# A change to a kernel

A Trainium2 kernel in raw Bass. Each change is traced through the code before it is run; then its result is given, and at the end why.

## The inputs

From the reference program:

~~~python
D_MODEL = 1024
BATCH = 1
SEQ = 512
DEPTH = 4
N_MIXERS = 3
EPS = 1e-6
CHUNK = 128
A_WIDTH = 2 * D_MODEL
A_GROUPS = 8
A_GROUP_DIM = A_WIDTH // A_GROUPS
HEAD_DIM = 128
B_HEADS = D_MODEL // HEAD_DIM
B_PATTERNS = ((128, 1), (512, 4), (2048, 16))
N_B_GROUPS = len(B_PATTERNS)
B_WIDTH = B_HEADS * HEAD_DIM
B_IN_WIDTH = 3 * N_B_GROUPS * B_WIDTH + B_WIDTH
ROPE_DIM = HEAD_DIM // 4
ROPE_THETA = 500000.0
POOL_SIZES = (2, 4, 8, 16)
N_POOL = len(POOL_SIZES)
C_WIDTH = 2 * D_MODEL
C_GROUP = C_WIDTH // N_POOL
N_A = (DEPTH + 2) // 3
N_B = (DEPTH + 1) // 3
N_C = DEPTH // 3
DEPTH_2 = 2
CHUNK_2 = 64
Q_BLOCK = 128
RMS_EPS = 1e-6
LN_EPS = 1e-5
ROPE_FRACTION = 4
DIFF_HEADS = D_MODEL // 256
DIFF_HEAD_DIM = 64
DIFF_WIDTH = DIFF_HEADS * 2 * DIFF_HEAD_DIM
CONV_CHANNELS = D_MODEL - DIFF_WIDTH
CONV_WIDTH = 31
SSM_CHANNELS = D_MODEL // 4
SSM_GROUP = 16
SSM_GROUPS = SSM_CHANNELS // SSM_GROUP
SSM_STATE = 64
DT_MIN = 1e-3
DT_MAX = 1e-1
MLA_V_DIM = 128
def setup_inputs(seed=0):
    out = dict(first_inputs(seed))
    for name, value in second_inputs(seed + 1).items():
        if name != "x":
            out[name + "_2"] = value
    return out
def setup_inputs(seed=0):
    import zlib
    import numpy as np
    out = dict(_drawn_inputs(seed))
    spreads = {}
    factors = {'b_q_gain': 4.858,
     'b_k_gain': 4.257,
     'l0_mix_post_2': 4.047,
     'l0_lambda_q1_2': 8.0,
     'l0_subln_2': 4.998,
     'l0_conv_ln_g_2': 5.233,
     'l0_conv_ln_b_2': 4.889,
     'l0_ffn_pre_2': 3.865,
     'l0_ffn_post_2': 5.583,
     'l1_mix_pre_2': 4.817,
     'l1_mix_post_2': 22.075,
     'l1_a_re_2': 64.0,
     'l1_a_im_2': 22.632,
     'l1_log_dt_2': 25.36,
     'l1_b_re_2': 29.488,
     'l1_b_im_2': 34.072,
     'l1_c_re_2': 29.472,
     'l1_c_im_2': 32.184,
     'l1_b_glu_2': 64.0,
     'l1_q_norm_2': 8.0,
     'l1_kv_norm_2': 6.965,
     'l1_ffn_pre_2': 14.516,
     'l1_ffn_post_2': 31.478}
    for name, (base, spread) in spreads.items():
        noise = np.random.default_rng([zlib.crc32(name.encode()), seed]).standard_normal(out[name].shape)
        drawn = base * np.exp(spread * noise) if base else spread * noise
        out[name] = __import__('jax').numpy.asarray(drawn.astype(out[name].dtype))
    for name, factor in factors.items():
        out[name] = (out[name] * factor).astype(out[name].dtype)
    return out
~~~

## The kernel

This version passes the check below. Parts that the changes do not touch are left out, as marked.

~~~python
import math
from contextlib import ExitStack
import numpy as np
import concourse.bass as bass
from concourse import mybir
from concourse.alu_op_type import AluOpType as ALU
ACT = mybir.ActivationFunctionType
AXIS = mybir.AxisListType
F32 = mybir.dt.float32
F32R = mybir.dt.float32r
I32 = mybir.dt.int32
P = 128
T = 512
D = 1024
KD = D // P
# ... lines 16 to 18 left out
AHEAD = 3
# ... lines 20 to 32 left out
SSM_TILES = 8
# ... lines 34 to 69 left out
class Unit:
    def __init__(self, first, loop=None, per=0):
        assert per % SLOTS == 0
        self.first, self.loop, self.per = first, loop, per
        self.slot, self.raw = first % SLOTS, first % RAW_SLOTS
    def __add__(self, n):
        return Unit(self.first + n, self.loop, self.per)
    def count(self, n):
        return self.first + n if self.loop is None else self.loop * self.per + (self.first + n)
    def loads(self):
        v = 16 * (self.first // RAW_SLOTS + 1)
        return v if self.loop is None else self.loop * (16 * self.per // RAW_SLOTS) + v
def lin(base, loop, per):
    return base if loop is None else loop * per + base
NAMES = [n for n, _ in STAGES]
SANDWICHED = [n for n in NAMES if n in ("e", "f0", "o", "f1")]
# ... lines 86 to 89 left out
P_NO = {n: i for i, n in enumerate(SANDWICHED)}
R_PRE, R_POST = {}, {}
for _n in NAMES:
    R_PRE[_n] = len(R_PRE) + len(R_POST)
# ... lines 94 to 100 left out
SQUARED, GATHERED, SUMMED, ROOTED = norm_counts(8, 12), norm_counts(6, 9), norm_counts(2, 4), norm_counts(1, 2)
OUTS = {"a0": 2, "b": 1, "c": 4, "a1": 2, "e": 1, "f0": 3, "o": 1, "f1": 3}
Y_TILES = {"a0": 16, "b": 8, "c": 16, "a1": 16, "e": 8, "f0": 22, "o": 8, "f1": 22}
O_NO = {n: sum(OUTS[q] for q in NAMES[:i]) for i, n in enumerate(NAMES)}
# ... lines 105 to 108 left out
def build(nc, stream, x_in, params_in, const_in, tables_in, ssm_in, x_out):
# ... lines 110 to 113 left out
    def sem(name):
        return ctx.enter_context(nc.semaphore(name))
    with ctx:
# ... lines 117 to 126 left out
        table = sb("table", [P, 2176])
        root = sb("root", [P, T])
        rstd = sb("rstd", [P, T])
        full = sb("full", [P, 2, T])
        sq = sb("sq", [P, T])
        ssq = sb("ssq", [P, T])
        arena = sb("arena", [P, 12800])
        work = sb("work", [P, 2304])
# ... lines 135 to 138 left out
        ps = ctx.enter_context(nc.psum_tensor("ps", [P, 8, T], F32))
        def view(at, *shape):
            n = int(np.prod(shape))
            assert at + n <= 12800, (at, n)
            a = arena[:, at:at + n]
            if len(shape) == 1:
                return a
            letters = "abcd"[:len(shape)]
            sizes = {c: s for c, s in zip(letters[1:], shape[1:])}
            return a.rearrange(f"p ({' '.join(letters)}) -> p {' '.join(letters)}", **sizes)
# ... lines 149 to 158 left out
        norm_squared, norm_summed, norm_added = sem("norm_squared"), sem("norm_summed"), sem("norm_added")
# ... lines 160 to 164 left out
        out_free = sem("out_free")
        a_masked = sem("a_masked")
        post_scaled, post_added = sem("post_scaled"), sem("post_added")
# ... lines 168 to 190 left out
        e_sub_arg, e_sub_spread = sem("e_sub_arg"), sem("e_sub_spread")
        ssm_loaded, o_prep, o_prepared = sem("ssm_loaded"), sem("o_prep"), sem("o_prepared")
# ... lines 193 to 202 stand in the diff
        v_copied, v_squared, v_stats, v_root = sem("v_copied"), sem("v_squared"), sem("v_stats"), sem("v_root")
        a_vector, a_silu, mix_done = sem("a_vector"), sem("a_silu"), sem("mix_done")
        v_stats_r = sem("v_rstd")
        def split_high(act, u):
            if u.loop is None and u.first >= total:
                return
            act.wait_ge(weights_loaded[u.raw], u.loads())
            if u.first >= SLOTS:
                act.wait_ge(units_done, u.count(1 - SLOTS))
            nc.scalar.activation(w_high[:, u.slot], raw[:, u.raw], ACT.Copy).then_inc(weights_high, 1)
        def split_low(dve, u):
            if u.loop is None and u.first >= total:
                return
            dve.wait_ge(weights_high, u.count(1))
            nc.vector.tensor_tensor(w_low[:, u.slot], raw[:, u.raw], w_high[:, u.slot].bitcast(F32),
                                    ALU.subtract).then_inc(weights_low, 1)
        def product(pe, u, bank, high, low, ready=None, tiles=KD, mid=None, begun=0):
# ... lines 220 to 230 left out
        def norm_square(act, r, m, src):
            if m >= 3:
                act.wait_ge(norm_gathered, GATHERED[r] + m - 2)
            elif m == 0 and r > 0:
                act.wait_ge(norm_summed, SUMMED[r])
            target = root if m == 0 else (sq, ssq)[m % 2]
            nc.scalar.activation(target[:], src, ACT.Square).then_inc(norm_squared, 1)
        def half_square(act, r, q, hf, src):
            act.wait_ge(norm_gathered, GATHERED[r] + (2, 3, 4 + 3 * hf, 5 + 3 * hf)[q])
            nc.scalar.activation(half_of((sq, ssq)[q % 2][:], hf), src, ACT.Square).then_inc(norm_squared, 1)
        def norm_gather(pool, r):
            for m in range(1, KD - 1):
# ... lines 243 to 245 left out
                nc.gpsimd.tensor_tensor(root[:], root[:], (sq, ssq)[m % 2][:], ALU.add).then_inc(norm_gathered, 1)
        def half_gather(pool, r):
            for m in range(1, 4):
# ... lines 249 to 251 left out
                nc.gpsimd.tensor_tensor(root[:], root[:], (sq, ssq)[m % 2][:], ALU.add).then_inc(norm_gathered, 1)
# ... lines 253 to 263 left out
        def norm_sums(pe, r, classes=False):
# ... lines 265 to 267 left out
            column_sums(root, 0, classes).then_inc(norm_summed, 1)
            pe.wait_ge(norm_squared, SQUARED[r] + 8)
            column_sums(ssq, 1, classes).then_inc(norm_summed, 1)
        def half_sums(pe, r, hf):
            pe.wait_ge(norm_added, 2 * r)
            for n, (buffer, signal, value) in enumerate(((root, norm_gathered, GATHERED[r] + 6 + 3 * hf),
# ... lines 274 to 278 left out
                mm.then_inc(norm_summed, 1)
# ... lines 280 to 300 left out
        def norm_rstd(dve, r):
            dve.wait_ge(norm_summed, SUMMED[r] + 2)
# ... lines 303 to 311 left out
        def half_added(dve, r, hf):
            dve.wait_ge(norm_summed, SUMMED[r] + 2 * hf + 2)
# ... lines 314 to 319 left out
        def late_spread_of(pe, name, bank):
            norm_spread(pe, R_PRE[name], bank).then_inc(late_spread, 1)
        def late_keep(act, name, bank, target):
            act.wait_ge(late_spread, S_NO[name] + 1)
            nc.scalar.activation(target, ps[:, bank], ACT.Copy).then_inc(late_kept, 1)
# ... lines 325 to 336 left out
        def low_of(dve, name, k):
            xk, gain, high, low = h_tile(name, k)
            dve.wait_ge(h_high_done, H_AT[name] + k + 1)
            nc.vector.scalar_tensor_tensor(out=low, in0=xk, scalar=gain, in1=high.bitcast(F32), op0=ALU.mult,
                                           op1=ALU.subtract).then_inc(h_low_done, 1)
# ... lines 342 to 346 left out
        def half_low(dve, name, k, hf):
            xk, gain, high, low = h_tile(name, k)
            dve.wait_ge(h_high_done, H_AT[name] + KD * hf + k + 1)
            nc.vector.scalar_tensor_tensor(out=half_of(low, hf), in0=half_of(xk, hf), scalar=gain,
                                           in1=half_of(high, hf).bitcast(F32), op0=ALU.mult,
                                           op1=ALU.subtract).then_inc(h_low_done, 1)
# ... lines 353 to 359 left out
        def out_product(pe, o, first, y_base, tiles=KD, r=None, last=False, following=None):
            def body(loop, at):
                per = 4 if loop is not None else 0
                for j in range(4):
                    u = Unit(first + at + j, loop, per)
                    pe.wait_ge(out_free, lin(8 * o + at + j + 1, loop, per))
# ... lines 366 to 368 left out
        def out_split(act, o, first, target=None, r=None, last=False, following=None):
            def body(loop, at):
                for j in range(4):
                    split_high(act, Unit(first + at + j + AHEAD, loop, 4 if loop is not None else 0))
                    if r is not None:
                        act.wait_ge(out_free, 8 * o + at + j + 3)
# ... lines 375 to 378 left out
        def out_take(dve, o, first, target, fresh=False, r=None, classes=False, last=False, following=None):
            def body(loop, at):
                per = 4 if loop is not None else 0
                for j in range(4):
# ... lines 383 to 396 left out
                    ins.then_inc(out_free, 1)
# ... lines 398 to 416 left out
        def a_tensor(pe, a, t, first, o, y_base, r, last=False, following=None):
# ... lines 418 to 463 left out
        def a_scalar(act, a, t, first, o, y_base, r, last=False, following=None):
# ... lines 465 to 497 left out
        def a_vector_part(dve, name, a, t, first, o, y_base, r, last=False, following=None):
# ... lines 499 to 521 left out
            for half in range(2):
                start = first + 16 + 24 * half
                with dve.Fori(0, 4) as i:
                    for j in range(2):
# ... lines 526 to 549 left out
                        nc.vector.tensor_tensor(full[:, j], a_t2[:, j], a_sz[:, j], ALU.mult).then_inc(a_vector, 1)
                        dve.wait_ge(y_high_done, lin(y_base + m + 1, i, 2))
                        nc.vector.tensor_tensor(y_low[:, bass.ds(2 * i + j, 1)], full[:, j:j + 1],
                                                y_high[:, bass.ds(2 * i + j, 1)].bitcast(F32),
                                                ALU.subtract).then_inc(y_low_done, 1)
# ... lines 555 to 600 left out
        def b_tensor(pe, t, first, o, y_base, r, last=False, following=None):
# ... lines 602 to 635 left out
            pe.wait_ge(out_free, 8 * o + 2)
            for i in range(2):
# ... lines 638 to 643 left out
                for j, u in B_SLOTS:
                    unit = b_unit(first, i, j, u)
                    tile, s, tr, pv, kn = b_steps(j, u)
# ... lines 647 to 663 left out
                    if (i, j, u) == (0, 0, 0):
                        norm_spread(pe, R_PRE["b"], 7).then_inc(b_r_spread, 1)
# ... lines 666 to 729 left out
        def b_scalar(act, first, o, y_base, r, last=False, following=None):
            norm_root(act, R_PRE["b"])
            for i in range(2):
                for n in range(len(B_TAIL) * i, 4 * B_PATTERNS):
                    split_high(act, Unit(first + n + AHEAD, i, B_HALF))
                for j, u in B_SLOTS:
                    unit = b_unit(first, i, j, u)
                    tile, s, tr, pv, kn = b_steps(j, u)
# ... lines 738 to 789 left out
        def b_vector(dve, first, o, y_base, r, last=False, following=None):
# ... lines 791 to 795 left out
            for i in range(2):
# ... lines 797 to 824 left out
                for j, u in B_SLOTS:
                    unit = b_unit(first, i, j, u)
                    tile, s, tr, pv, kn = b_steps(j, u)
# ... lines 828 to 933 left out
        def tail_tensor(pe, name, o, first, y_base, tiles=KD, begun=0, banks=(6, 7, 6, 7)):
# ... lines 935 to 1003 left out
        def tail_scalar(act, name, o, first, target, split=0):
# ... lines 1005 to 1043 left out
        def tail_vector(dve, name, o, first, target, fresh, split=0, banks=(6, 7, 6, 7)):
            p, r, following = P_NO[name], R_POST[name], AFTER.get(name)
            done = 2 * KD * p
# ... lines 1047 to 1183 left out
        def c_scalar(act, first, o, y_base, r, following=None):
# ... lines 1185 to 1214 left out
        def c_vector(dve, first, o, y_base, following=None):
# ... lines 1216 to 1283 left out
        F_NAMES = ("f0", "f1")
# ... lines 1285 to 1289 left out
        def f_tensor(pe, f, t, first, o, y_base, r, last=False):
            at, done, name = first, 0, F_NAMES[f]
# ... lines 1292 to 1314 left out
        def f_scalar(act, f, first, o, y_base, r, last=False):
            at, done, name = first, 0, F_NAMES[f]
            norm_root(act, R_PRE[name])
            for q, tiles in enumerate(FF_GROUPS):
                def body(i):
                    for j in range(2):
# ... lines 1321 to 1331 left out
                        nc.scalar.activation(y_high[:, bass.ds(m, 1)], full[:, j:j + 1], ACT.Copy).then_inc(y_high_done, 1)
# ... lines 1333 to 1339 left out
        def f_vector(dve, f, first, o, y_base, r, last=False):
            at, done, name = first, 0, F_NAMES[f]
            norm_rstd(dve, R_PRE[name])
            for q, tiles in enumerate(FF_GROUPS):
                def body(i):
                    for j in range(2):
# ... lines 1346 to 1356 left out
                        dve.wait_ge(y_low_done, lin(y_base + done + j - 1, i, 2))
                        nc.vector.tensor_tensor(full[:, j], ps[:, 2 + j], rstd[:], ALU.mult).then_inc(f_up_taken, 1)
                        dve.wait_ge(f_up_taken, lin(n + 3, i, 2))
                        dve.wait_ge(f_silu, lin(n + 1, i, 2))
                        nc.vector.tensor_tensor(full[:, j], full[:, j], f_sz[:, j], ALU.mult).then_inc(f_full, 1)
                        dve.wait_ge(y_high_done, lin(y_base + done + j + 1, i, 2))
                        nc.vector.tensor_tensor(y_low[:, bass.ds(m, 1)], full[:, j:j + 1], y_high[:, bass.ds(m, 1)].bitcast(F32),
                                                ALU.subtract).then_inc(y_low_done, 1)
# ... lines 1365 to 1377 left out
        E_END_SLOT, E_SUM_SLOT, E_HEAD_SLOT = (27, 35, 43, 47), (28, 36, 45, 48), (29, 37, 46, 49)
# ... lines 1379 to 1439 left out
        def e_tensor(pe, t, first, o, y_base, r, last=False):
# ... lines 1441 to 1455 left out
            pe.wait_ge(out_free, 8 * o + 2)
            for slot in range(E_SLOTS):
                at, kind, n = e_unit(slot)
# ... lines 1459 to 1478 left out
                elif kind is not None:
                    bank, waits = e_bank(kind, n)
# ... lines 1481 to 1553 left out
                summed, norm = e_in(E_SUM_SLOT, slot), e_in(E_HEAD_SLOT, slot)
# ... lines 1555 to 1570 left out
                if norm is not None:
                    pe.wait_ge(e_sub_rstd, norm + 1)
# ... lines 1573 to 1588 left out
        def e_scalar(act, first, o, y_base, r, last=False):
            def high(k):
                act.wait_ge(e_y_full, k + 1)
                nc.scalar.activation(y_high[:, k], full[:, k % 2], ACT.Copy).then_inc(y_high_done, 1)
            act.wait_ge(e_lam_done, 2)
            nc.scalar.activation(e_lam, e_lsum, ACT.Exp).then_inc(e_lam_exp, 1)
            for slot in range(E_SLOTS):
                at, kind, n = e_unit(slot)
# ... lines 1597 to 1611 left out
                summed, norm = e_in(E_SUM_SLOT, slot), e_in(E_HEAD_SLOT, slot)
# ... lines 1613 to 1626 left out
                if end is not None:
# ... lines 1628 to 1630 left out
                    nc.scalar.activation(sq[:], ps[:, 7], ACT.Square).then_inc(e_o_copied, 1)
# ... lines 1632 to 1670 left out
        def e_vector(dve, first, o, y_base, r, last=False):
            dve.wait_ge(table_loaded, 16 * (TABLED.index("e") + 1))
            def low(k):
                dve.wait_ge(y_high_done, y_base + k + 1)
                nc.vector.tensor_tensor(y_low[:, k], full[:, k % 2], y_high[:, k].bitcast(F32),
                                        ALU.subtract).then_inc(y_low_done, 1)
# ... lines 1677 to 1685 left out
            nc.vector.tensor_tensor(e_lsum[:, 0:1], e_lam[:, 1:2], e_lam[:, 0:1], ALU.subtract).then_inc(e_lam_done, 1)
            dve.wait_ge(e_lam_done, 3)
            nc.vector.tensor_scalar(e_neglam, e_lsum[:, 0:1], -LAM_INIT, None, op0=ALU.add).then_inc(e_lam_done, 1)
            for slot in range(E_SLOTS):
                at, kind, n = e_unit(slot)
# ... lines 1691 to 1694 left out
                summed, norm, kept = e_in(E_SUM_SLOT, slot), e_in(E_HEAD_SLOT, slot), e_in(E_HEAD_SLOT, slot - 1)
# ... lines 1696 to 1711 left out
                if norm is not None:
                    dve.wait_ge(e_sub_root, norm + 1)
# ... lines 1714 to 1732 left out
                if n is not None:
# ... lines 1734 to 1737 left out
                    nc.vector.tensor_tensor(ssq[:], ps[:, n % 2], table[:, T:2 * T], ALU.mult).then_inc(e_turned, 1)
# ... lines 1739 to 1807 left out
                if norm is not None:
                    k = E_Y_HEAD[norm]
                    dve.wait_ge(e_sub_spread, norm + 1)
                    dve.wait_ge(e_o_copied, 2 * norm + 2)
                    if k >= 2:
                        dve.wait_ge(y_low_done, y_base + k - 1)
                    nc.vector.scalar_tensor_tensor(out=full[:, k % 2], in0=e_osb, scalar=par("subln"),
                                                   in1=ps[:, e_sub_bank(norm)], op0=ALU.mult, op1=ALU.mult).then_inc(e_y_full, 1)
                if slot == 41:
                    split_low(dve, Unit(first + len(E_PLAN) + AHEAD))
# ... lines 1818 to 1821 left out
        def e_gpsimd(pool):
            pool.wait_ge(table_loaded, 16 * (TABLED.index("e") + 1))
            for slot in range(E_SLOTS):
                n = e_rot_tile(slot)
                if n is not None:
# ... lines 1827 to 1838 stand in the diff
                if next_bu < SSM_TILES and at >= O_SSM * (next_bu - 1) + O_BANKS:
                    out += [("bu", next_bu)]
                    next_bu += 1
                if next_cy < SSM_TILES and at >= O_SSM * (next_cy + 1):
                    out += [("cy", next_cy)]
# ... lines 1844 to 1847 left out
                if n > 0 and at < O_SSM * SSM_TILES:
                    at = min(at + O_PER_STEP, O_SSM * SSM_TILES)
                    out += [("state", at)]
                if n == 2 * NBLK - 1:
                    out += [("uq", 2)]
# ... lines 1853 to 1860 left out
        POWERS, EA, EB = 9, 16, 32
        assert 2 ** POWERS == T and EA * EB == T
        o_kn = view(0, MLA_HEADS, T)
        o_yacc = view(0, KD, T)
        o_v = view(3072, NBLK, O_WIDE)
        o_kr = view(6144, T)
        o_q = view(6656, 2, 3, T)
        o_lat = view(6656, 3, T)
        o_us = view(9728, 2, T)
        o_e = view(10752, 2, 2, T)
        o_sg = o_e[:, 0]
# ... lines 1872 to 1880 stand in the diff
        o_col = table[:, 4 * T:4 * T + 24]
        o_max = o_col[:, 0:1]
        o_neg, o_sum, o_inv = ([o_col[:, 2 * n + q:2 * n + q + 1] for q in range(2)] for n in range(1, 4))
        o_roots2, o_rstds2 = ([o_col[:, 8 + 8 * n + 4 * q:12 + 8 * n + 4 * q] for q in range(2)] for n in range(2))
        o_mag, o_f, o_sin, o_cos = small[:, 0:8], small[:, 8:24], small[:, 24:96], small[:, 96:168]
        o_x72, o_k72 = view(12320, 72), view(12392, 72)
# ... lines 1887 to 1892 stand in the diff
        TURN_2 = float(np.round((TURN - TURN_1) * 2 ** 18) / 2 ** 18)
        TURN_3 = TURN - TURN_1 - TURN_2
# ... lines 1895 to 1909 left out
        def o_tensor(pe, t, first, o, y_base, r, last=False):
# ... lines 1911 to 1920 left out
            pe.wait_ge(out_free, 8 * o + 2)
            for event, n in O_EVENTS:
                if event == "head":
                    head_tensor(pe, "f0", "o", first, (0, 1, 2, 3))
# ... lines 1925 to 1927 left out
                if event == "bu":
# ... lines 1929 to 1932 left out
                    else:
                        pe.wait_ge(o_ssm, O_SSM * (n - 1) + O_BANKS)
                    rows = slice(32 * (n % 4), 32 * (n % 4) + 32)
                    for c in range(2):
                        mm = nc.tensor.matmul(ps[:, 2 + c], o_b[rows, n // 4, c], o_us[rows, n // 4], start=True,
                                              stop=True, tile_position=(32 * (n % 4), 0))
                    mm.then_inc(o_bu, 1)
                if event == "cy":
                    m = n
                    pe.wait_ge(o_ssm, O_SSM * (m + 1))
                    if m == 0:
                        pe.wait_ge(o_c_done, 6)
# ... lines 1945 to 1952 stand in the diff
                    pe.wait_ge(o_squared, 1 if n == 0 else 3)
                    tiles = (0,) if n == 0 else (1, 2)
# ... lines 1955 to 1959 left out
                if event == "norm":
# ... lines 1961 to 1969 left out
                if event == "kn":
# ... lines 1971 to 1991 left out
                if event == "uq":
# ... lines 1993 to 1995 left out
                    for m in range(3):
                        lin_n = O_Q_LIN[n] + m
                        wait_lin(lin_n)
                        if m == 0 and n > 0:
                            pe.wait_ge(o_turned, n + 1)
# ... lines 2001 to 2005 left out
                if event == "step":
                    s, w, tr, v, end = o_step(n)
                    if v is not None:
# ... lines 2009 to 2012 left out
                        if v == 0:
                            pe.wait_ge(o_turned, 1)
                        if b == 0 and h == 2:
                            pe.wait_ge(o_turned, 4)
# ... lines 2017 to 2026 left out
                    if s is not None:
                        h, b = divmod(s, NBLK)
                        q = o_q[:, h // 2 % 2]
                        pe.wait_ge(o_roped, h // 2 + 2)
# ... lines 2031 to 2050 left out
        def o_scalar(act, first, o, y_base, r, last=False):
            def copy(target, lin_n, wait, width=T):
                act.wait_ge(*wait)
                nc.scalar.activation(target, ps[:, o_bank(lin_n), 0:width], ACT.Copy).then_inc(o_lin, 1)
            act.dma_start(work[:, 512:1536], ssm_in).then_inc(ssm_loaded, 16)
            lin_small = 0
            for event, n in O_EVENTS:
                if event == "head":
# ... lines 2059 to 2073 stand in the diff
                    act.wait_ge(units_done, u.count(1))
                    if n == 4:
                        nc.scalar.activation(o_kn[:, n - 2], ps[:, o_bank(n)], ACT.Square).then_inc(o_squared, 1)
                    copy((o_lat[:, 2], o_kr)[n - 4], n, (units_done, u.count(1)))
                if event == "sum":
                    act.wait_ge(o_args, n + 1)
                    nc.scalar.activation(o_roots2[n], o_rstds2[n], ACT.Sqrt).then_inc(o_roots, 1)
                if event == "norm":
# ... lines 2082 to 2085 left out
                if event == "kn":
                    u = Unit(first + O_KN)
                    split_high(act, u + AHEAD)
# ... lines 2089 to 2127 left out
                        act.wait_ge(o_soft, O_SOFT * (s + 1))
                        nc.scalar.activation(o_p[:, s % 2, 0:width], ps[:, o_score_bank(s), 0:width], ACT.Exp,
                                             bias=o_neg[s % 2], scale=192 ** -0.5, accum_out=o_sum[s % 2]).then_inc(o_exp, 1)
# ... lines 2131 to 2139 stand in the diff
                    split_high(act, u + AHEAD)
                    act.wait_ge(units_done, u.count(1))
                    act.wait_ge(o_ssm, O_SSM * SSM_TILES)
                    for m in range(2):
                        nc.scalar.activation(o_sg[:, m], ps[:, 2 + m], ACT.Sigmoid, bias=par("glu_b", m)).then_inc(o_sig, 1)
                if event == "gate":
                    for m in range(2):
                        act.wait_ge(o_gated, m + 1)
                        nc.scalar.activation(y_high[:, O_Y_SSM + m], full[:, m], ACT.Copy).then_inc(y_high_done, 1)
            tail_scalar(act, "o", o, first + O_OUT, o_yacc)
        prepared = [0]
        def o_prepare(dve, part):
# ... lines 2152 to 2209 left out
            for part, (first, second, op) in enumerate(((a_re, a_im, ALU.add), (a_im, a_re, ALU.subtract))):
# ... lines 2211 to 2219 left out
        def o_vector(dve, first, o, y_base, r, last=False):
            def low(k, value):
                dve.wait_ge(y_high_done, y_base + k + 1)
# ... lines 2223 to 2233 stand in the diff
                dve.wait_ge(ssm_loaded, 16)
                wide = [P, SSM_TILES, 32]
                fr, fi = (f.unsqueeze(2).to_broadcast(wide) for f in (o_f[:, 0:8], o_f[:, 8:16]))
                w1, w2 = (o_w[:, 256 * c:256 * c + 256].rearrange("p (j h) -> p j h", j=SSM_TILES) for c in range(2))
                nc.vector.tensor_tensor(w1, o_c[:, 0], fi, ALU.mult).then_inc(o_c_done, 1)
                nc.vector.tensor_tensor(w2, o_c[:, 1], fi, ALU.mult).then_inc(o_c_done, 1)
                dve.wait_ge(o_c_done, 2)
                nc.vector.tensor_tensor(o_c[:, 0], o_c[:, 0], fr, ALU.mult).then_inc(o_c_done, 1)
                nc.vector.tensor_tensor(o_c[:, 1], o_c[:, 1], fr, ALU.mult).then_inc(o_c_done, 1)
                dve.wait_ge(o_c_done, 4)
                nc.vector.tensor_tensor(o_c[:, 0], o_c[:, 0], w2, ALU.subtract).then_inc(o_c_done, 1)
                nc.vector.scalar_tensor_tensor(out=o_c[:, 1], in0=o_c[:, 1], scalar=-1.0, in1=w1, op0=ALU.mult,
                                               op1=ALU.subtract).then_inc(o_c_done, 1)
                dve.wait_ge(o_c_done, 6)
            def op(j, out, a, b, op, wait):
                if O_SSM * j + wait > 0:
                    dve.wait_ge(o_ssm, O_SSM * j + wait)
                nc.vector.tensor_tensor(out, a, b, op).then_inc(o_ssm, 1)
            def state(start, end):
# ... lines 2253 to 2274 stand in the diff
                        dve.wait_ge(o_ssm, O_SSM * j + 6)
                        nc.vector.tensor_tensor_scan(o_s[:], mag, o_s[:], 0.0, ALU.mult, ALU.add).then_inc(o_ssm, 1)
# ... lines 2277 to 2293 stand in the diff
                    dve.wait_ge(o_scaled, n - 1)
                nc.vector.reciprocal(o_inv[n % 2], o_sum[n % 2]).then_inc(o_inverse, 1)
            at, step = 0, None
# ... lines 2297 to 2308 stand in the diff
                    state(at, at + 2)
                    if step is not None:
                        inverse(step)
                        step = None
                    state(at + 2, n)
                    at = n
                    dve.wait_ge(o_ssm, at)
                    if n == 8:
                        prepare_c()
                if event == "sum":
# ... lines 2319 to 2323 left out
                if event == "norm":
                    dve.wait_ge(o_lin, 6)
                    nc.vector.tensor_tensor(o_kr, o_kr, o_r, ALU.mult).then_inc(o_us_scaled, 1)
                    def latent_low(m):
                        dve.wait_ge(o_n_high, m + 1)
                        nc.vector.tensor_tensor(h_low[:, (2, 0, 1)[m]], o_lat[:, m], h_high[:, (2, 0, 1)[m]].bitcast(F32),
                                                ALU.subtract).then_inc(o_n_low, 1)
# ... lines 2331 to 2338 left out
                    latent_low(2)
                    rope(0, ps[:, 7], o_kr)
# ... lines 2341 to 2347 stand in the diff
                    if step is not None:
                        inverse(step)
# ... lines 2350 to 2363 left out
                if event == "take":
                    dve.wait_ge(o_cy, 4 * n + 4)
                    nc.vector.scalar_tensor_tensor(out=o_us[:, n], in0=o_us[:, n], scalar=par("d_skip", n), in1=ps[:, 4],
# ... lines 2367 to 2373 stand in the diff
                    for m in range(2):
                        dve.wait_ge(o_sig, m + 1)
                        dve.wait_ge(o_cy, SSM_TILES)
                        nc.vector.tensor_tensor(full[:, m], o_us[:, m], o_sg[:, m], ALU.mult).then_inc(o_gated, 1)
# ... lines 2378 to 2394 stand in the diff
                pool.wait_ge(o_small_done, done[0])
                n = 1
                while n < size:
                    shape = [P, SSM_TILES, n]
                    cos = o_cos[:, 8 * power:8 * power + 8].unsqueeze(2).to_broadcast(shape)
                    sin = o_sin[:, 8 * power:8 * power + 8].unsqueeze(2).to_broadcast(shape)
                    tmp = o_tmp[:, 0:SSM_TILES * n].rearrange("p (j n) -> p j n", j=SSM_TILES)
                    re, im = tab[:, 0, :, 0:n], tab[:, 1, :, 0:n]
                    new_re, new_im = tab[:, 0, :, n:2 * n], tab[:, 1, :, n:2 * n]
                    tt(new_re, re, cos, ALU.mult)
                    tt(tmp, im, sin, ALU.mult)
                    tt(new_re, new_re, tmp, ALU.subtract)
                    tt(new_im, im, cos, ALU.mult)
# ... lines 2408 to 2431 stand in the diff
            for s in range(RAW_SLOTS):
                sp.dma_start(raw[:, s], stream[s]).then_inc(weights_loaded[s], 16)
# ... lines 2434 to 2439 left out
            for k in range(KD):
                sp.wait_ge(post_added, 2 * KD * P_NO[names[-1]] + k + 1)
                sp.dma_start(x_out[k * P:(k + 1) * P, 0:HALF], half_of(x[:, k], 0)).then_inc(x_stored, 16)
            for k in range(KD):
                sp.wait_ge(post_added, 2 * KD * P_NO[names[-1]] + KD + k + 1)
# ... lines 2445 to 2447 left out
        def _(act):
# ... lines 2449 to 2452 left out
            if TABLED:
                act.dma_start(table[:], tables_in[TABLE_OF[TABLED[0]]]).then_inc(table_loaded, 16)
# ... lines 2455 to 2462 left out
            for n, name in enumerate(names):
# ... lines 2464 to 2478 left out
                if name in TABLED[:-1]:
                    act.dma_start(table[:], tables_in[TABLE_OF[TABLED[TABLED.index(name) + 1]]]).then_inc(table_loaded, 16)
        @block.vector
        def _(dve):
            dve.sem_inc(out_free, 2)
# ... lines 2484 to 2512 left out
        def _(pe):
            for n, name in enumerate(names):
                last = n == len(names) - 1
                r = R_POST.get(name, None if last else R_PRE[name] + 1)
                following = None if last or name in P_NO else names[n + 1]
                if name in ("a0", "a1"):
                    a_tensor(pe, AGAIN[name], H_AT[name], FIRST[name], O_NO[name], Y_BASE[name], r, last, following)
                if name == "b":
                    b_tensor(pe, H_AT[name], FIRST[name], O_NO[name], Y_BASE[name], r, last, following)
                if name == "c":
                    c_tensor(pe, H_AT[name], FIRST[name], O_NO[name], Y_BASE[name], r)
                if name == "e":
                    e_tensor(pe, H_AT[name], FIRST[name], O_NO[name], Y_BASE[name], r, last)
                if name == "o":
                    o_tensor(pe, H_AT[name], FIRST[name], O_NO[name], Y_BASE[name], r, last)
                if name in ("f0", "f1"):
                    f_tensor(pe, AGAIN[name], H_AT[name], FIRST[name], O_NO[name], Y_BASE[name], r, last)
        @block.gpsimd
        def _(pool):
            norm_gather(pool, 0)
            for n, name in enumerate(names):
                last = n == len(names) - 1
# ... lines 2535 to 2540 stand in the diff
                    half_gather(pool, r)
                    if not last:
# ... lines 2543 to 2567 left out
def stream_e(w_in, w_out):
    def conv(m):
        return [unit_rows(w_in, 12 + m), unit_rows(w_in, 16 + m)]
    def head(h):
# ... lines 2572 to 2695 left out
    for j, at in ((0, 0), (1, 2)):
# ... lines 2697 to 2723 left out
~~~

## The check

Each version is built for the chip and then run in the instruction-level simulator with its race detector on. The run must end, and the outputs must be finite and agree with the reference within bounds. A version can fail by a data race, a semaphore race, a deadlock, NaN or inf, wrong values, a read of memory that it has not written, or a refusal by the build. The simulator fills memory that was never written with NaN and refuses most reads of bytes that still belong to an earlier tile. The race detector takes semaphore waits and drains, with what follows from them, as order. Queue order serves between TensorE's matmuls and transposes, except in the row-tile case below; on another engine it does not order a compute instruction's write after an earlier compute instruction's read, whatever the distance. It also counts as data races, when nothing orders them, two engines on one PSUM bank and 32-partition quadrant, reads included; two matmuls from different row tiles of one tiling mode into one bank and quadrant; and two Pool instructions in which different Q7 cores both read or both write the same 16 partitions, the cores being counted from each operand's start partition. A wait on an engine's compute instruction covers its earlier compute instructions. Most reads of SBUF or PSUM bytes last written under another tensor's name are refused, padding included.

## Change 1, to the kernel above

~~~diff
--- before.py
+++ after.py
@@ -193,10 +193,11 @@
         o_spread, o_scaled, o_inverse = sem("o_spread"), sem("o_scaled"), sem("o_inverse")
         o_us_scaled, o_args = sem("o_us_scaled"), sem("o_args")
         o_c_done, o_small_done = sem("o_c_done"), sem("o_small_done")
+        o_e_moved = sem("o_e_moved")
         o_e_done, o_lin, o_squared, o_sums, o_roots = sem("o_e_done"), sem("o_lin"), sem("o_squared"), sem("o_sums"), sem("o_roots")
         o_rstds, o_normed, o_n_high, o_n_low = sem("o_rstds"), sem("o_normed"), sem("o_n_high"), sem("o_n_low")
         o_rot, o_turned, o_cosed, o_roped = sem("o_rot"), sem("o_turned"), sem("o_cosed"), sem("o_roped")
-        o_bu, o_ssm, o_cy, o_taken, o_gelu = sem("o_bu"), sem("o_ssm"), sem("o_cy"), sem("o_taken"), sem("o_gelu")
+        o_bu, o_ssm, o_cy, o_taken = sem("o_bu"), sem("o_ssm"), sem("o_cy"), sem("o_taken")
         o_z_high, o_z_low, o_sig, o_gated, o_small = sem("o_z_high"), sem("o_z_low"), sem("o_sig"), sem("o_gated"), sem("o_small")
         o_scores, o_soft, o_exp = sem("o_scores"), sem("o_soft"), sem("o_exp")
         o_t_done, o_wt_copied, o_pv = sem("o_t_done"), sem("o_wt_copied"), sem("o_pv")
@@ -1827,12 +1828,12 @@
                     pool.wait_ge(e_rot, n + 1)
                     pool.wait_ge(e_taken, 3)
                     nc.gpsimd.tensor_tensor(e_qk[:, n], e_qk[:, n], table[:, 0:T], ALU.mult).then_inc(e_cosed, 1)
-        O_SSM, O_BANKS, O_PER_STEP = 14, 5, 4
+        O_SSM, O_BANKS, O_PER_STEP = 12, 5, 4
         O_STEPS = NBLK * MLA_HEADS + 3
         def o_events():
-            out = [("head", 0), ("bu", 0), ("state", 8), ("u", 4), ("bu", 1), ("state", 14), ("sum", 0),
-                   ("cy", 0), ("state", 22), ("u", 5), ("bu", 2), ("state", 28), ("cy", 1), ("sum", 1), ("norm", 0),
-                   ("state", 36), ("kn", 0), ("v", 0), ("bu", 3), ("uq", 0), ("state", 42), ("uq", 1), ("cy", 2)]
+            out = [("head", 0), ("bu", 0), ("state", 8), ("u", 4), ("bu", 1), ("state", 12), ("sum", 0),
+                   ("cy", 0), ("state", 20), ("u", 5), ("bu", 2), ("state", 24), ("cy", 1), ("sum", 1), ("norm", 0),
+                   ("state", 32), ("kn", 0), ("v", 0), ("bu", 3), ("uq", 0), ("state", 36), ("uq", 1), ("cy", 2)]
             at, next_bu, next_cy, taken = 3 * O_SSM, 4, 3, 0
             for n in range(O_STEPS):
                 out += [("step", n)]
@@ -1872,9 +1873,12 @@
         o_wt = work[:, 0:T]
         o_b = work[:, 512:1024].rearrange("p (g c s) -> p g c s", g=2, c=2)
         o_c = work[:, 1024:1536].rearrange("p (c j h) -> p c j h", c=2, j=SSM_TILES)
-        o_tmp = work[:, 1536:2048]
+        o_tmp = work[:, 0:512]
+        o_t = work[:, 1536:2048]
         o_ea = work[:, 2048:2304].rearrange("p (c j n) -> p c j n", c=2, j=SSM_TILES)
-        o_eb = sq[:].rearrange("p (c j n) -> p c j n", c=2, j=SSM_TILES)
+        o_eb = work[:, 1536:2048].rearrange("p (c j n) -> p c j n", c=2, j=SSM_TILES)
+        o_made = view(5120, 5, 2, T)
+        o_kept = nc.dram_tensor("o_turns", (SSM_TILES, P, 2 * T), F32, kind="Internal").ap()
         o_p = table[:, 2 * T:4 * T].rearrange("p (s t) -> p s t", s=2)
         o_a, o_s, o_w = root, rstd, ssq
         o_r = o_p[:, 0]
@@ -1887,6 +1891,7 @@
         o_c8 = [view(12464 + 8 * n, 8) for n in range(10)]
         LN2_1, LN2_2 = 0.693359375, float(np.log(2.0)) - 0.693359375
         O_SOFT = 3
+        O_STORED = 16 * (SSM_TILES - 2)
         O_EVENTS = o_events()
         TURN = 2 * np.pi
         TURN_1 = 6.28125
@@ -1945,8 +1950,8 @@
                     if m == 4:
                         pe.wait_ge(o_taken, 1)
                     out = ps[32 * (m % 4):32 * (m % 4) + 32, 4]
-                    for c in range(2):
-                        mm = nc.tensor.matmul(out, o_c[:, c, m], full[:, c], start=c == 0, stop=c == 1,
+                    for c, product_of in enumerate((full[:, 0], full[:, 1], sq[:], o_w[:])):
+                        mm = nc.tensor.matmul(out, o_c[:, c // 2, m], product_of, start=c == 0, stop=c == 3,
                                               tile_position=(0, 32 * (m % 4)))
                     mm.then_inc(o_cy, 1)
                 if event == "sum":
@@ -2059,15 +2064,16 @@
                     norm_root(act, R_PRE["o"])
                     for m in range(4):
                         u = Unit(first + m)
-                        if m == 3:
+                        if m < 2:
+                            split_high(act, u + 1 + AHEAD)
+                        if m == 2:
                             act.wait_ge(table_loaded, 16 * (TABLED.index("o") + 1))
                             late_keep(act, "o", 7, o_r)
-                        else:
-                            split_high(act, u + 1 + AHEAD)
                         act.wait_ge(units_done, u.count(1))
                         if m >= 2:
                             nc.scalar.activation(o_kn[:, m - 2], ps[:, o_bank(m)], ACT.Square).then_inc(o_squared, 1)
                         copy((o_us[:, 0], o_us[:, 1], o_lat[:, 0], o_lat[:, 1])[m], m, (units_done, u.count(1)))
+                    split_high(act, Unit(first + 3 + AHEAD))
                 if event == "u":
                     u = Unit(first + n)
                     split_high(act, u + AHEAD)
@@ -2131,9 +2137,9 @@
                 if event == "gelu":
                     for m in range(2):
                         act.wait_ge(o_taken, m + 1)
-                        nc.scalar.activation(o_us[:, m], o_us[:, m], ACT.Gelu_apprx_tanh).then_inc(o_gelu, 1)
+                        nc.scalar.activation(o_us[:, m], o_us[:, m], ACT.Gelu_apprx_tanh).then_inc(o_z_high, 1)
                     for m in range(2):
-                        act.wait_ge(o_gelu, m + 1)
+                        act.wait_ge(o_z_high, m + 1)
                         nc.scalar.activation(h_high[:, 3 + m], o_us[:, m], ACT.Copy).then_inc(o_z_high, 1)
                 if event == "glu":
                     u = Unit(first + O_GLU)
@@ -2223,11 +2229,11 @@
                 nc.vector.tensor_tensor(y_low[:, k], value, y_high[:, k].bitcast(F32), ALU.subtract).then_inc(y_low_done, 1)
             def rope(n, bank, tile):
                 dve.wait_ge(o_rot, n + 1)
-                nc.vector.tensor_tensor(o_w[:], bank, table[:, T:2 * T], ALU.mult).then_inc(o_turned, 1)
+                nc.vector.tensor_tensor(o_t, bank, table[:, T:2 * T], ALU.mult).then_inc(o_turned, 1)
                 nc.vector.tensor_tensor(tile, tile, table[:, 0:T], ALU.mult).then_inc(o_cosed, 1)
                 dve.wait_ge(o_turned, n + 1)
                 dve.wait_ge(o_cosed, n + 1)
-                nc.vector.tensor_tensor(tile, tile, o_w[:], ALU.add).then_inc(o_roped, 1)
+                nc.vector.tensor_tensor(tile, tile, o_t, ALU.add).then_inc(o_roped, 1)
                 dve.wait_ge(o_roped, n + 1)
             dve.wait_ge(table_loaded, 16 * (TABLED.index("o") + 1))
             def prepare_c():
@@ -2253,22 +2259,25 @@
                 for n in range(start, end):
                     j, n = divmod(n, O_SSM)
                     cos, sin = o_e[:, j % 2, 0], o_e[:, j % 2, 1]
-                    b_re, b_im, x_re, x_im = ps[:, 2], ps[:, 3], full[:, 0], full[:, 1]
+                    b_re, b_im = ps[:, 2], ps[:, 3]
                     mag = o_mag[:, j:j + 1].to_broadcast([P, T])
                     if n == 0:
                         dve.wait_ge(o_bu, j + 1)
-                        dve.wait_ge(o_e_done, 2 * j + 2)
+                        if j < 2:
+                            dve.wait_ge(o_e_done, 2 * SSM_TILES)
+                        else:
+                            dve.wait_ge(o_e_moved, O_STORED + 16 * (j - 1))
                         op(j, o_a[:], cos, b_re, ALU.mult, 0)
                     if n == 1:
-                        op(j, o_w[:], sin, b_im, ALU.mult, 0)
+                        op(j, o_t, sin, b_im, ALU.mult, 0)
                     if n == 2:
-                        op(j, o_a[:], o_a[:], o_w[:], ALU.add, 2)
+                        op(j, o_a[:], o_a[:], o_t, ALU.add, 2)
                     if n == 3:
                         op(j, o_s[:], cos, b_im, ALU.mult, 0)
                     if n == 4:
-                        op(j, o_w[:], sin, b_re, ALU.mult, 3)
+                        op(j, o_t, sin, b_re, ALU.mult, 3)
                     if n == 5:
-                        op(j, o_s[:], o_s[:], o_w[:], ALU.subtract, 5)
+                        op(j, o_s[:], o_s[:], o_t, ALU.subtract, 5)
                     if n == 6:
                         nc.vector.tensor_tensor_scan(o_a[:], mag, o_a[:], 0.0, ALU.mult, ALU.add).then_inc(o_ssm, 1)
                     if n == 7:
@@ -2277,17 +2286,15 @@
                     if n == 8:
                         if j > 0:
                             dve.wait_ge(o_cy, j)
-                        op(j, x_re, cos, o_a[:], ALU.mult, 7)
+                        op(j, full[:, 0], cos, o_a[:], ALU.mult, 7)
                     if n == 9:
-                        op(j, o_w[:], sin, o_s[:], ALU.mult, 8)
+                        dve.wait_ge(o_ssm, O_SSM * j + 8)
+                        nc.vector.scalar_tensor_tensor(out=full[:, 1], in0=sin, scalar=-1.0, in1=o_s[:], op0=ALU.mult,
+                                                       op1=ALU.mult).then_inc(o_ssm, 1)
                     if n == 10:
-                        op(j, x_re, x_re, o_w[:], ALU.subtract, 10)
+                        op(j, sq[:], sin, o_a[:], ALU.mult, 8)
                     if n == 11:
-                        op(j, x_im, cos, o_s[:], ALU.mult, 8)
-                    if n == 12:
-                        op(j, o_w[:], sin, o_a[:], ALU.mult, 11)
-                    if n == 13:
-                        op(j, x_im, x_im, o_w[:], ALU.add, 13)
+                        op(j, o_w[:], cos, o_s[:], ALU.mult, 8)
             def inverse(n):
                 dve.wait_ge(o_exp, n + 1)
                 if n >= 2:
@@ -2297,12 +2304,13 @@
             for event, n in O_EVENTS:
                 if event == "head":
                     norm_rstd(dve, R_PRE["o"])
-                    for m in range(3):
+                    for m in range(2):
                         split_low(dve, Unit(first + m + 1 + AHEAD))
                     dve.wait_ge(late_kept, S_NO["o"] + 1)
                     for m in range(2):
                         dve.wait_ge(o_lin, m + 1)
                         nc.vector.tensor_tensor(o_us[:, m], o_us[:, m], o_r, ALU.mult).then_inc(o_us_scaled, 1)
+                    split_low(dve, Unit(first + 3 + AHEAD))
                 if event == "u":
                     split_low(dve, Unit(first + n + AHEAD))
                 if event == "state":
@@ -2341,7 +2349,7 @@
                 if event in ("kn", "v", "uq", "glu"):
                     split_low(dve, Unit(first + {"kn": O_KN, "v": O_VN, "uq": O_UQ, "glu": O_GLU}[event] + n + AHEAD))
                 if event == "uq":
-                    assert at % O_SSM in (0, 8)
+                    assert at % O_SSM not in (2, 5)
                     rope(n + 1, ps[:, o_turn_bank(n)], o_q[:, n % 2, 2])
                 if event == "step":
                     s, w, tr, v, end = o_step(n)
@@ -2367,7 +2375,7 @@
                                                    op0=ALU.mult, op1=ALU.add).then_inc(o_taken, 1)
                 if event == "gelu":
                     for m in range(2):
-                        dve.wait_ge(o_z_high, m + 1)
+                        dve.wait_ge(o_z_high, m + 3)
                         nc.vector.tensor_tensor(h_low[:, 3 + m], o_us[:, m], h_high[:, 3 + m].bitcast(F32),
                                                 ALU.subtract).then_inc(o_z_low, 1)
                 if event == "gate":
@@ -2378,17 +2386,15 @@
                     for m in range(2):
                         low(O_Y_SSM + m, full[:, m])
             tail_vector(dve, "o", o, first + O_OUT, o_yacc, True)
-        def o_gpsimd(pool):
+        def o_tables(pool):
             done = [0]
             def tt(out, a, b, op):
                 nc.gpsimd.tensor_tensor(out, a, b, op).then_inc(o_small_done, 1)
                 done[0] += 1
                 pool.wait_ge(o_small_done, done[0])
             pool.wait_ge(o_prepared, 1)
-            if "e" in names:
-                pool.wait_ge(out_free, 8 * (O_NO["e"] + 1) + 2)
-            early = o_e[:, 1].rearrange("p c (j n) -> p c j n", j=SSM_TILES)[:, :, :, 0:EB]
-            for tab, size, power in ((early, EB, 0), (o_ea, EA, 5)):
+            pool.wait_ge(post_added, 2 * KD * (P_NO["e"] + 1))
+            for tab, size, power in ((o_eb, EB, 0), (o_ea, EA, 5)):
                 for c in range(2):
                     nc.gpsimd.memset(tab[:, c, :, 0:1], float(1 - c)).then_inc(o_small_done, 1)
                     done[0] += 1
@@ -2408,24 +2414,28 @@
                     tt(tmp, re, sin, ALU.mult)
                     tt(new_im, new_im, tmp, ALU.add)
                     n, power = 2 * n, power + 1
-            pool.wait_ge(norm_summed, SUMMED[R_PRE["o"]] + 2)
-            nc.gpsimd.tensor_copy(o_eb, early).then_inc(o_small_done, 1)
-            pool.wait_ge(o_small_done, done[0] + 1)
-            done[0] += 1
             for j in range(SSM_TILES):
                 shape = [P, EA, EB]
                 a_cos, a_sin = (o_ea[:, c, j].unsqueeze(2).to_broadcast(shape) for c in range(2))
                 b_cos_, b_sin_ = (o_eb[:, c, j].unsqueeze(1).to_broadcast(shape) for c in range(2))
-                e_cos, e_sin = (o_e[:, j % 2, c].rearrange("p (a b) -> p a b", a=EA) for c in range(2))
+                target = o_e[:, j] if j < 2 else o_made[:, (j - 2) % 5]
+                e_cos, e_sin = (target[:, c].rearrange("p (a b) -> p a b", a=EA) for c in range(2))
                 tmp = o_tmp.rearrange("p (a b) -> p a b", a=EA)
-                if j >= 2:
-                    pool.wait_ge(o_ssm, O_SSM * (j - 1))
+                if j == 7:
+                    pool.wait_ge(o_e_moved, 16 * 5)
                 for out, first, second, op in ((e_cos, (a_cos, b_cos_), (a_sin, b_sin_), ALU.subtract),
                                                (e_sin, (a_sin, b_cos_), (a_cos, b_sin_), ALU.add)):
                     tt(out, first[0], first[1], ALU.mult)
                     tt(tmp, second[0], second[1], ALU.mult)
                     nc.gpsimd.tensor_tensor(out, out, tmp, op).then_inc(o_e_done, 1)
                     pool.wait_ge(o_e_done, 2 * j + (1 if op == ALU.subtract else 2))
+                if j >= 2:
+                    pool.dma_start(o_kept[j], target.rearrange("p c t -> p (c t)")).then_inc(o_e_moved, 16)
+        def o_gpsimd(pool):
+            for j in range(2, SSM_TILES):
+                pool.wait_ge(o_e_moved, O_STORED + 16 * (j - 2))
+                pool.wait_ge(o_ssm, O_SSM * (j - 1))
+                pool.dma_start(o_e[:, j % 2].rearrange("p c t -> p (c t)"), o_kept[j]).then_inc(o_e_moved, 16)
         block = ctx.enter_context(nc.Block())
         @block.sync
         def _(sp):
@@ -2535,6 +2545,8 @@
                 r = R_POST.get(name, None if last else R_PRE[name] + 1)
                 if name == "e":
                     e_gpsimd(pool)
+                if name == "f0":
+                    o_tables(pool)
                 if name == "o":
                     o_gpsimd(pool)
                 if name in P_NO:
~~~

### Trace

1. The diff, in order.
- Semaphores: `o_e_moved` is added and `o_gelu` removed, so the count is unchanged.
- `O_SSM` goes from 14 to 12 and the event constants follow.
- Buffers: `o_tmp` becomes work 0:512, `o_t` and `o_eb` share work 1536:2048, `o_made` is arena 5120:10240, and `o_kept` is DRAM.
- `O_STORED` = 96.
- `cy` issues four matmuls, reading `full`, `sq` and `ssq`.
- Head: the third split moves behind the copies, and `late_keep` moves to m == 2.
- Gelu now counts on `o_z_high`, and VectorE waits m + 3.
- Rope uses `o_t`.
- `state` has 12 operations.
- Pool: `o_tables` runs in f0, with stores from a ring of five. `o_gpsimd` only loads.

2. State arithmetic. Does the split product keep its meaning? The old x_re was cos·a − sin·s and the old x_im was cos·s + sin·a. The new `full[:, 0]` is cos·a, `full[:, 1]` is −sin·s, `sq` is sin·a and `o_w` is cos·s. `o_c[:, c // 2, m]` gives weight 0 to the first two and weight 1 to the last two, with start at c == 0 and stop at c == 3. The sum is equal.

3. State waits, j = 0.
- n=2 waits 2, n=4 waits 3 (so the n=2 read of `o_t` is over), and n=5 waits 5.
- n=8 waits 7 (scan 6 is done), and n=9, 10 and 11 wait 8 (scan 7 is done).

For j = 3, n=0 waits 36, which covers the previous tile's n=11 read of `o_s`. Before `full`, `sq` and `ssq` are rewritten, n=8 waits `o_cy` ≥ 3, which is the completed product of tile 2. `cy` 7 waits 96. `bu` n waits 12(n−1)+5, after the reads of banks 2 and 3 at n=0, 1, 3 and 4. All of these are ordered.

4. Can rope overwrite a live `o_t`? It is live only when `at % 12` is 2 or 5. The events give 24 at norm, 32 and 36 at uq 0 and 1, and multiples of four later (residues 0, 4, 8). Each state event ends in a wait for `at`, so the old read has finished. Rope finishes with a wait on `o_roped`. No conflict.

5. `o_eb` shares bytes with `o_t`. The first write of `o_t` is at j=0, n=1, after `dve.wait_ge(o_e_done, 2 * SSM_TILES)` = 16. Pool reaches 16 only after its last use of both small tables. `o_tmp` at work 0:512 overlaps `o_wt`, which is used at steps after the same count. The ssm load goes to 512:1536 and is disjoint.

6. Counts of `o_e_moved`. Stores j=2..6 reach 80. The j=7 wait for 16·5 = 80 therefore needs all five stores complete, and no sixth is issued yet. Store 7 makes 96. Load 2 waits 96 and `o_ssm` 12, load 3 waits 112 and 24, and load 7 waits 176 and 72. VectorE waits 112 for j=2 and 192 for j=7. Each value is the full total of everything issued, so the Trainium skill's warning in DMA: Bandwidth & Descriptors about two DMAs sharing one semaphore does not bite. DRAM reads follow all the writes.

7. Could the loads deadlock? Load j needs tile j−2, which needs only earlier loads, and Pool issues the loads before its gathers for o. `o_tables` needs `post_added` 16, which is the end of e, and `o_prepared`; the callers of `o_prepare` are left out. Nothing printed forms a cycle.

8. Head. ScalarE splits units 4 and 5, keeps the spread at m=2, copies m=2 and m=3, then splits 6. VectorE splits 4 and 5, scales, then splits 6. The head's four products need only units 0..3, so unit 6 may come late. The place of the spread inside `head_tensor` is left out.

9. Gelu. `o_z_high` goes 1, 2 for the gelus and 3, 4 for the copies, all on ScalarE in order. VectorE waits 3 and 4, which is right. TensorE's waits before the glu product are left out and unchanged.

10. Who owns arena 5120:10240? The slots are 5120, 6144, 7168, 8192 and 9216, each 1024 wide. The f0 buffers are left out. In o, `o_kr` is at 6144, `o_lat`/`o_q` at 6656, and `o_us` at 9728, overlapping slot 4. Pool's j=7 wait proves that stores 2..6 have read their slots, and f0's post gathers follow that wait on Pool. The o head depends on those, so slots 1..4 are closed. Slot 0 is used twice, and its second store, j=7, is issued after that wait.

11. What overwrites slot 0? `o_v = view(3072, NBLK, O_WIDE)` spans 3072 to 6144 (4 × 768), so 5120:6144 is part of block 2 and all of block 3. Who waits for 96 before `v` writes? Pool's load 2 does, and VectorE does by 112 at tile 2, n=0. Tile 2 begins in `("state", 32)`. VectorE's norm event, which makes the latent operands, is before that. Unit 7 (`v`) is split on VectorE at `u` 4, since 4 + 3 = 7, also before. TensorE meets `cy` 1 (needs 24) before `v`, and `bu` 3 (needs 29) after it.

12. Does f0's gather order store 7 all the same? `half_gather` increments tell of Pool's own instructions. By the same skill page, a DMA's data movement is known to be over through its full completion count, and nobody has taken 96 by then. The evacuation of `v` is in left-out lines. The printed VectorE branch for `v` only calls `split_low`, so the printed dependencies let the write go with store 7 unobserved.

13. Forecast. Arithmetic, state waits, semaphore counts and space all close. What stays open is the read of 5120:6144 by the last table store against the write of `o_v`, with the first waits on 96 or more lying beside or after its chain. A data race is the likeliest failure, with left-out f0 arena users pointing the same way. A pass remains plausible if a hidden `v` wait follows VectorE's tile 2.

Verdict before the run: it fails with a data race (chance of passing: 50 in 100).

### Result

The version failed with a data race.

~~~text
RaceCondition: Single-core race (core 0)
WRITE(arena) without proper synchronization with prior op READ(arena) that updates o_e_moved to 96, but this WRITE only waited on o_e_moved >= 80. The prior op is SDMA packets on SWDGE queue 0 (qPoolDynamic) engines 0,1,2,3,4,5,6,7,8,9,10,11,12,13,14,15 (#5 on engine 0).
Prior Instruction I-21452 :  PL DMACopy wait:S[o_e_done]>=16 out=[dt.float32@o_turns_set+917504:[[1024, 128], [1, 1024]]] in=[dt.float32@arena_set+5120:[[12800, 128], [1, 1024]]] queue=qPoolDynamic mode=Copy oob_is_err=True cce_op=AluOpType.bypass single_packet=False ant_dge_precooked=False  update:S[o_e_moved]+=16
Current Instruction I-2884 : ACT Activation wait:S[o_small]>=11 out=[dt.float32@arena_set+5120:[[12800, 128], [1, 256]]] in=[dt.float32@ps_set+512:[[4096, 128], [1, 256]], 0, 1, 0] func=ActivationFunctionType.Copy  update:S[o_lin]++1
~~~

## Trying a fix

Step 12 found this: the READ is the table store 7, raising `o_e_moved` to 96; the WRITE is ScalarE's 256-column copy at arena 5120, ordered only after 80. Pool must take 96 at the end of `o_tables`, before f0's `half_gather`, so every later consumer inherits it.

~~~diff
--- before.py
+++ after.py
@@ -2432,4 +2432,5 @@
                 if j >= 2:
                     pool.dma_start(o_kept[j], target.rearrange("p c t -> p (c t)")).then_inc(o_e_moved, 16)
+            pool.wait_ge(o_e_moved, O_STORED)
         def o_gpsimd(pool):
             for j in range(2, SSM_TILES):
~~~

Six stores make exactly 96, and the loads start only after that count, so the wait is exact and cannot block on a load. ScalarE waits on gathers that Pool issues after it, which orders the `o_v` copy behind store 7. No space changes. The remaining risk is a fault hidden until now, such as left-out TensorE waits on `o_z_high`, whose counts 1 and 2 now belong to the gelus. Chance of passing: 77 in 100.

The patched version passed the check.

The run confirms the cure in the simulator; the patched version was not run on a chip. The wait over-orders: f0's gathers on `root` now wait for store 7, an overlap given up. Pool need not be the engine that takes 96: a ScalarE wait for 96 in the "kn" branch, before the copies into `o_v`, would be narrower, but it was not run and those copies are in left-out lines. The path from f0's gathers to the `o_v` copy also runs through left-out callers; the pass bears it out. "Every later consumer" is too wide: only work ordered after Pool's wait inherits 96. The forecast's TensorE waits on `o_z_high` guessed at left-out lines.

## Why change 1 failed

By the Trainium skill's DMA: Bandwidth & Descriptors, the full completion count shows that a DMA has finished, its reads included; a wait placed before a store is issued says nothing of that store. The earlier kernel had no staging ring at arena 5120:10240 and no table stores: Pool built the eight large tables directly in `o_e`.

On a chip the store could read V values and spoil the table kept for tile 7. The hazard is real by that page, although long delay makes it rare likely; not run.

The trace in hindsight. The forecast of a data race was right, and steps 11 and 12 decided it. Step 11 rested on unprinted values of `NBLK` and `O_WIDE` (4 × 768) and on a guessed unit number for `v`; step 12 rested on a left-out evacuation. The message settles that write as ScalarE's, and its address and width fit 3072 + 2 × 768 + 512. It also settles the doubt in step 13 about a hidden wait on that path. The pass of the patched version shows that step 13's other suspicion, left-out f0 users of the arena, brings no further fault in the simulator. In step 6, "the full total of everything issued" is too wide for VectorE's waits: load 3 may already be issued when VectorE waits for 112. The wait is still safe, because Pool issues load 3 only after 112, so its increments come after those that the wait counts.

To carry over. When DMA stores from a reused staging ring are added over existing buffers, take the last store of each slot and find, for every later writer of those bytes that the store's own ring does not already order, something that shows that store complete, such as a wait for its full count, that the writer makes or inherits. A wait for the earlier stores, issued before it, does not cover it.
